# Kernel tail reworked: expert-row loads merged into runs, sample rows summed on the tensor engine, final add and output stores signalled per half tile

A Trainium2 kernel in raw Bass, reviewed for correctness before it was run.

## The reference

~~~python
import math
import jax, jax.numpy as jnp
from jax import lax
import numpy as np
D_MODEL = 1024
BATCH = 1
SEQ = 512
DEPTH = 1
DEC_BATCH = 8
DEC_SEQ = 4
PAST_LEN = 1024
PAGE_SIZE = 128
HEAD_DIM = 64
CONV_CH = D_MODEL // 4
WINDOWS = (128, 512, 2048)
DILATIONS = (1, 4, 16)
N_DIL_GROUPS = len(WINDOWS)
HEADS_PER_GROUP = (D_MODEL - CONV_CH) // (N_DIL_GROUPS * HEAD_DIM)
N_ATTN_HEADS = N_DIL_GROUPS * HEADS_PER_GROUP
ATTN_WIDTH = N_ATTN_HEADS * HEAD_DIM
N_STEPS = WINDOWS[0] // DILATIONS[0]
N_KEYS = N_STEPS + 1
BLK = 128
CONV_K = 3
N_BUCKETS = 32
MAX_DISTANCE = WINDOWS[-1]
N_EXPERTS = 64
TOP_K = 8
N_ROUTE_GROUPS = 8
TOPK_GROUPS = 4
D_EXPERT = D_MODEL // 4
ROUTED_SCALE = 2.5
MOE_CHUNK = 512
RMS_EPS = 1e-6
N_PROJ = 3 * ATTN_WIDTH + 3 * CONV_CH
kernel_name = 'hymba_dilated_swa_shortconv_moe_step'
def _rmsnorm(x, g):
    xf = x.astype(jnp.float32)
    y = xf * lax.rsqrt(jnp.mean(xf * xf, axis=-1, keepdims=True) + RMS_EPS)
    return (y * g.astype(jnp.float32)).astype(x.dtype)
def _adaln(c, w_ada, b_ada):
    m = jax.nn.silu(c) @ w_ada + b_ada
    return jnp.split(m[:, None, :], 6, axis=-1)
def _t5_bucket(dist):
    max_exact = N_BUCKETS // 2
    df = jnp.maximum(dist, 1).astype(jnp.float32)
    large = max_exact + (jnp.log(df / max_exact) / math.log(MAX_DISTANCE / max_exact)
                         * (N_BUCKETS - max_exact)).astype(jnp.int32)
    large = jnp.minimum(large, N_BUCKETS - 1)
    return jnp.where(dist < max_exact, dist, large)
def _step_bias(rel_bias_g, dil):
    dist = jnp.arange(N_KEYS, dtype=jnp.int32) * dil
    return rel_bias_g[_t5_bucket(dist)].T.astype(jnp.float32)
def _dilated_attn_prompt(q, k, v, bias_k, dil):
    B_, S_, H, dh = q.shape
    L = S_ // dil
    Bd = B_ * dil
    def to_sub(a):
        return a.reshape(B_, L, dil, H, dh).transpose(0, 2, 1, 3, 4).reshape(Bd, L, H, dh)
    qs, ks, vs = to_sub(q), to_sub(k), to_sub(v)
    nb = -(-L // BLK)
    Lp = nb * BLK
    pad_end = Lp - L
    qb = jnp.pad(qs, ((0, 0), (0, pad_end), (0, 0), (0, 0))).reshape(Bd, nb, BLK, H, dh)
    def band(a):
        ap = jnp.pad(a, ((0, 0), (BLK, pad_end), (0, 0), (0, 0)))
        prev = ap[:, :Lp].reshape(Bd, nb, BLK, H, dh)
        cur = ap[:, BLK:].reshape(Bd, nb, BLK, H, dh)
        return jnp.concatenate([prev, cur], axis=2)
    kb, vb = band(ks), band(vs)
    s = jnp.einsum('znqhd,znkhd->znhqk', qb, kb,
                   preferred_element_type=jnp.float32) * (HEAD_DIM ** -0.5)
    qi = jnp.arange(BLK)[:, None]
    kj = jnp.arange(2 * BLK)[None, :]
    step = qi + BLK - kj
    key_sub = jnp.arange(nb)[:, None, None] * BLK - BLK + kj[None]
    valid = (step >= 0)[None] & (step <= N_STEPS)[None] & (key_sub >= 0)
    bias = bias_k[:, jnp.clip(step, 0, N_STEPS)]
    s = jnp.where(valid[None, :, None], s + bias[None, None], -jnp.inf)
    m = jnp.max(s, axis=-1, keepdims=True)
    p = jnp.exp(s - m)
    z = jnp.sum(p, axis=-1, keepdims=True)
    o = jnp.einsum('znhqk,znkhd->znqhd', (p / z).astype(vb.dtype), vb)
    lse = (m + jnp.log(z))[..., 0]
    o = o.reshape(Bd, Lp, H, dh)[:, :L]
    o = o.reshape(B_, dil, L, H, dh).transpose(0, 2, 1, 3, 4).reshape(B_, S_, H, dh)
    lse = lse.transpose(0, 1, 3, 2).reshape(Bd, Lp, H)[:, :L]
    lse = lse.reshape(B_, dil, L, H).transpose(0, 2, 1, 3).reshape(B_, S_, H)
    return o, lse
def _dilated_attn_sample(q, k_new, v_new, k_buf, v_buf, bias_k, dil):
    Wb = k_buf.shape[1]
    T = q.shape[1]
    k_ext = jnp.concatenate([k_buf.astype(k_new.dtype), k_new], axis=1)
    v_ext = jnp.concatenate([v_buf.astype(v_new.dtype), v_new], axis=1)
    idx = Wb + jnp.arange(T)[:, None] - jnp.arange(N_KEYS)[None, :] * dil
    valid = idx >= 0
    idx_c = jnp.maximum(idx, 0)
    kg = k_ext[:, idx_c]
    vg = v_ext[:, idx_c]
    s = jnp.einsum('bthd,btkhd->bhtk', q, kg,
                   preferred_element_type=jnp.float32) * (HEAD_DIM ** -0.5)
    s = jnp.where(valid[None, None], s + bias_k[:, None, :][None], -jnp.inf)
    m = jnp.max(s, axis=-1, keepdims=True)
    p = jnp.exp(s - m)
    z = jnp.sum(p, axis=-1, keepdims=True)
    o = jnp.einsum('bhtk,btkhd->bthd', (p / z).astype(vg.dtype), vg)
    lse = (m + jnp.log(z))[..., 0].transpose(0, 2, 1)
    return o, lse, k_ext[:, -Wb:], v_ext[:, -Wb:]
def _moe(h, w_router, b_router, w_gate_e, w_up_e, w_down_e, w_gate_s, w_up_s, w_down_s):
    B_, T_, D = h.shape
    xt = h.reshape(-1, D)
    n = xt.shape[0]
    scores = jax.nn.sigmoid((xt @ w_router).astype(jnp.float32))
    sel = scores + b_router.astype(jnp.float32)
    grp = sel.reshape(n, N_ROUTE_GROUPS, N_EXPERTS // N_ROUTE_GROUPS)
    grp_score = jnp.sum(lax.top_k(grp, 2)[0], axis=-1)
    _, gidx = lax.top_k(grp_score, TOPK_GROUPS)
    gmask = jnp.any(gidx[..., None] == jnp.arange(N_ROUTE_GROUPS), axis=1)
    emask = jnp.repeat(gmask, N_EXPERTS // N_ROUTE_GROUPS, axis=1)
    _, eidx = lax.top_k(jnp.where(emask, sel, -jnp.inf), TOP_K)
    w = jnp.take_along_axis(scores, eidx, axis=-1)
    w = w / jnp.sum(w, axis=-1, keepdims=True) * ROUTED_SCALE
    gates = jnp.sum(jax.nn.one_hot(eidx, N_EXPERTS, dtype=jnp.float32) * w[..., None], axis=1)
    gates = gates.astype(xt.dtype)
    chunk = min(MOE_CHUNK, n)
    pad = (-n) % chunk
    xp = jnp.pad(xt, ((0, pad), (0, 0))).reshape(-1, chunk, D)
    gp = jnp.pad(gates, ((0, pad), (0, 0))).reshape(-1, chunk, N_EXPERTS)
    def chunk_fn(args):
        xc, gc = args
        a = jnp.einsum('nd,edf->nef', xc, w_gate_e)
        b = jnp.einsum('nd,edf->nef', xc, w_up_e)
        hc = jax.nn.silu(a) * b * gc[..., None]
        return jnp.einsum('nef,efd->nd', hc, w_down_e)
    routed = lax.map(chunk_fn, (xp, gp)).reshape(-1, D)[:n]
    shared = (jax.nn.silu(xt @ w_gate_s) * (xt @ w_up_s)) @ w_down_s
    return (routed + shared).reshape(B_, T_, D)
def _trunk_layer(x, c, conv_prev, attend, rel_bias, norm1_g, norm2_g, w_ada, b_ada, w_in,
                 q_norm_g, k_norm_g, conv_w, w_o, w_router, b_router, w_gate_e, w_up_e,
                 w_down_e, w_gate_s, w_up_s, w_down_s):
    B_, T_, _ = x.shape
    sh1, sc1, g1, sh2, sc2, g2 = _adaln(c, w_ada, b_ada)
    h = _rmsnorm(x, norm1_g) * (1 + sc1) + sh1
    proj = h @ w_in
    A, C = ATTN_WIDTH, CONV_CH
    q, k, v, u_in, gate_b, gate_c = jnp.split(
        proj, [A, 2 * A, 3 * A, 3 * A + C, 3 * A + 2 * C], axis=-1)
    q = _rmsnorm(q.reshape(B_, T_, N_ATTN_HEADS, HEAD_DIM), q_norm_g)
    k = _rmsnorm(k.reshape(B_, T_, N_ATTN_HEADS, HEAD_DIM), k_norm_g)
    v = v.reshape(B_, T_, N_ATTN_HEADS, HEAD_DIM)
    outs, lses, states = [], [], []
    for g in range(N_DIL_GROUPS):
        hs = slice(g * HEADS_PER_GROUP, (g + 1) * HEADS_PER_GROUP)
        bias_k = _step_bias(rel_bias[:, hs], DILATIONS[g])
        o, lse, k_keep, v_keep = attend(g, q[:, :, hs], k[:, :, hs], v[:, :, hs], bias_k)
        outs.append(o)
        lses.append(lse)
        states += [k_keep, v_keep]
    wg = jax.nn.softmax(jnp.stack(lses, axis=0), axis=0)
    attn = jnp.concatenate(
        [(outs[g] * wg[g][..., None].astype(outs[g].dtype)).reshape(B_, T_, -1)
         for g in range(N_DIL_GROUPS)], axis=-1)
    u = gate_c * u_in
    up = jnp.concatenate([conv_prev.astype(u.dtype), u], axis=1)
    conv = sum(conv_w[j] * up[:, j:j + T_] for j in range(CONV_K))
    conv_out = gate_b * conv
    x = x + g1 * (jnp.concatenate([attn, conv_out], axis=-1) @ w_o)
    h2 = _rmsnorm(x, norm2_g) * (1 + sc2) + sh2
    x = x + g2 * _moe(h2, w_router, b_router, w_gate_e, w_up_e, w_down_e,
                      w_gate_s, w_up_s, w_down_s)
    states.append(up[:, -(CONV_K - 1):])
    return x, states
def setup_inputs(seed: int = 0) -> dict:
    key = jax.random.key(seed)
    ks = jax.random.split(key, 40)
    f32 = jnp.float32
    def nrm(k, shape, s):
        return jax.random.normal(k, shape, f32) * s
    wbs = [min(w, PAST_LEN) for w in WINDOWS]
    cshape = lambda wb: (DEPTH, DEC_BATCH, wb, HEADS_PER_GROUP, HEAD_DIM)
    return {
        'x_prompt': nrm(ks[0], (BATCH, SEQ, D_MODEL), 1.0),
        'x_sample': nrm(ks[1], (DEC_BATCH, DEC_SEQ, D_MODEL), 1.0),
        'c_prompt': nrm(ks[2], (BATCH, D_MODEL), 1.0),
        'c_sample': nrm(ks[3], (DEC_BATCH, D_MODEL), 1.0),
        'cache_k_w128': nrm(ks[4], cshape(wbs[0]), 1.0),
        'cache_v_w128': nrm(ks[5], cshape(wbs[0]), 1.0),
        'cache_k_w512': nrm(ks[6], cshape(wbs[1]), 1.0),
        'cache_v_w512': nrm(ks[7], cshape(wbs[1]), 1.0),
        'cache_k_w2048': nrm(ks[8], cshape(wbs[2]), 1.0),
        'cache_v_w2048': nrm(ks[9], cshape(wbs[2]), 1.0),
        'state_conv': nrm(ks[10], (DEPTH, DEC_BATCH, CONV_K - 1, CONV_CH), 1.0),
        'rel_bias': nrm(ks[11], (N_BUCKETS, N_ATTN_HEADS), 0.5),
        'norm1_g': 1.0 + nrm(ks[12], (DEPTH, D_MODEL), 0.01),
        'norm2_g': 1.0 + nrm(ks[13], (DEPTH, D_MODEL), 0.01),
        'w_ada': nrm(ks[14], (DEPTH, D_MODEL, 6 * D_MODEL), 0.5 * D_MODEL ** -0.5),
        'b_ada': nrm(ks[15], (DEPTH, 6 * D_MODEL), 0.02),
        'w_in': nrm(ks[16], (DEPTH, D_MODEL, N_PROJ), D_MODEL ** -0.5),
        'q_norm_g': 1.0 + nrm(ks[17], (DEPTH, HEAD_DIM), 0.01),
        'k_norm_g': 1.0 + nrm(ks[18], (DEPTH, HEAD_DIM), 0.01),
        'conv_w': nrm(ks[19], (DEPTH, CONV_K, CONV_CH), CONV_K ** -0.5),
        'w_o': nrm(ks[20], (DEPTH, ATTN_WIDTH + CONV_CH, D_MODEL), (ATTN_WIDTH + CONV_CH) ** -0.5),
        'w_router': nrm(ks[21], (DEPTH, D_MODEL, N_EXPERTS), D_MODEL ** -0.5),
        'b_router': nrm(ks[22], (DEPTH, N_EXPERTS), 0.01),
        'w_gate_e': nrm(ks[23], (DEPTH, N_EXPERTS, D_MODEL, D_EXPERT), D_MODEL ** -0.5),
        'w_up_e': nrm(ks[24], (DEPTH, N_EXPERTS, D_MODEL, D_EXPERT), D_MODEL ** -0.5),
        'w_down_e': nrm(ks[25], (DEPTH, N_EXPERTS, D_EXPERT, D_MODEL), D_EXPERT ** -0.5),
        'w_gate_s': nrm(ks[26], (DEPTH, D_MODEL, D_EXPERT), D_MODEL ** -0.5),
        'w_up_s': nrm(ks[27], (DEPTH, D_MODEL, D_EXPERT), D_MODEL ** -0.5),
        'w_down_s': nrm(ks[28], (DEPTH, D_EXPERT, D_MODEL), D_EXPERT ** -0.5),
    }
def reference(x_prompt, x_sample, c_prompt, c_sample, cache_k_w128, cache_v_w128,
              cache_k_w512, cache_v_w512, cache_k_w2048, cache_v_w2048, state_conv,
              rel_bias, norm1_g, norm2_g, w_ada, b_ada, w_in, q_norm_g, k_norm_g, conv_w,
              w_o, w_router, b_router, w_gate_e, w_up_e, w_down_e, w_gate_s, w_up_s,
              w_down_s):
    layer_w = (norm1_g, norm2_g, w_ada, b_ada, w_in, q_norm_g, k_norm_g, conv_w, w_o,
               w_router, b_router, w_gate_e, w_up_e, w_down_e, w_gate_s, w_up_s, w_down_s)
    caches_k = (cache_k_w128, cache_k_w512, cache_k_w2048)
    caches_v = (cache_v_w128, cache_v_w512, cache_v_w2048)
    def prompt_attend(g, q, k, v, bias_k):
        o, lse = _dilated_attn_prompt(q, k, v, bias_k, DILATIONS[g])
        keep = min(WINDOWS[g], k.shape[1])
        return o, lse, k[:, -keep:], v[:, -keep:]
    yp = x_prompt
    states_p = []
    for l in range(DEPTH):
        conv0 = jnp.zeros((yp.shape[0], CONV_K - 1, CONV_CH), yp.dtype)
        yp, st = _trunk_layer(yp, c_prompt, conv0, prompt_attend, rel_bias,
                              *[w[l] for w in layer_w])
        states_p.append(st)
    ys = x_sample
    states_s = []
    for l in range(DEPTH):
        def sample_attend(g, q, k, v, bias_k, l=l):
            return _dilated_attn_sample(q, k, v, caches_k[g][l], caches_v[g][l],
                                        bias_k, DILATIONS[g])
        ys, st = _trunk_layer(ys, c_sample, state_conv[l], sample_attend, rel_bias,
                              *[w[l] for w in layer_w])
        states_s.append(st)
    sp = [jnp.stack([states_p[l][i] for l in range(DEPTH)]) for i in range(7)]
    ss = [jnp.stack([states_s[l][i] for l in range(DEPTH)]) for i in range(7)]
    k128_p, v128_p, k512_p, v512_p, k2048_p, v2048_p, conv_p = sp
    k128_s, v128_s, k512_s, v512_s, k2048_s, v2048_s, conv_s = ss
    return (yp, ys, k128_p, v128_p, k512_p, v512_p, k2048_p, v2048_p, conv_p,
            k128_s, v128_s, k512_s, v512_s, k2048_s, v2048_s, conv_s)
_drawn_inputs = setup_inputs
def setup_inputs(seed=0):
    import zlib
    import numpy as np
    out = dict(_drawn_inputs(seed))
    spreads = {}
    factors = {}
    for name, (base, spread) in spreads.items():
        noise = np.random.default_rng([zlib.crc32(name.encode()), seed]).standard_normal(out[name].shape)
        drawn = base * np.exp(spread * noise) if base else spread * noise
        out[name] = __import__('jax').numpy.asarray(drawn.astype(out[name].dtype))
    for name, factor in factors.items():
        out[name] = (out[name] * factor).astype(out[name].dtype)
    return out
~~~

## The kernel before

This version passed the check below.

Parts that the change does not touch are left out, as marked.

~~~python
from contextlib import ExitStack
import numpy as np
import concourse.bass as bass
from concourse import mybir
F32 = mybir.dt.float32
BF16 = mybir.dt.bfloat16
I32 = mybir.dt.int32
ALU = mybir.AluOpType
ACT = mybir.ActivationFunctionType
AX = mybir.AxisListType.X
P = 128
D = 1024
KD = D // P
SEQ = 512
DIL = 4
PT_ = SEQ // DIL
B = 8
T = 4
NS = B * T
NTOK = SEQ + NS
TILES = 5
SAMPLE = 4
ORDER = [4, 0, 1, 2, 3]
TAIL = [0, 1, 2, 3, 4]
G = 3
H = 4
DH = 64
GW = H * DH
AW = G * GW
CC = 256
TOP = 8
NE = 64
FE = 256
NPROJ = 3 * AW + 3 * CC
WB = (128, 512, 1024)
DILS = (1, 4, 16)
STEPS = 128
NEG = -1.0e30
EPS = 1e-6
SEC = 6 * D
ADA_W = 2048
ADA_R = SEC // ADA_W
ADA_C = ADA_W // 512
PJ_W = 384
WO_W = (384, 384, 256)
RING = 3
KB = 3
VB = 7
SLOT = KD * PJ_W
NVEC = 9
VL = 2 * P
KEYS = (128, 128, 64)
SEG = tuple(k + NS for k in KEYS)
SOFF = (0, SEG[0], SEG[0] + SEG[1])
SW = sum(SEG)
HROW = D + 2 * NE
ET = 3
ROLES = 16
QUART = NE // ROLES
CAPS = (160, 128, 128) + (96,) * 5 + (64,) * 8
UNIT = 64
EXTRA = 6
NU = ROLES * EXTRA
ITERS = QUART + EXTRA
FAR = 1024.0
PLACES = (((1, 0, 128, 0),),
# ... lines 67 to 76 left out
NT = len(PLACES)
# ... lines 78 to 80 left out
SERVED = []
for _t in range(NT):
    SERVED += sorted({c for c, _, _, _ in PLACES[_t]} - set(SERVED))
BEGUN = [min(t for t in range(NT) if any(p[0] == c for p in PLACES[t])) for c in SERVED]
ENDED = [max(t for t in range(NT) if any(p[0] == c for p in PLACES[t])) for c in SERVED]
WB_N = 4
GROUPS = ((0, 1, 2), (3, 4, 5), (6, 7, 8), (9, 10))
SLOT_STEP = {1: (2, 0), 4: (3, 0), 6: (0, 1), 9: (1, 1)}
XB_N = 4
YB_N = 3
# ... lines 91 to 98 left out
CST = {}
# ... lines 100 to 105 left out
CSTW = _off
# ... lines 107 to 182 left out
KSEG = (((0, 0, 256), (1, 256, 384)), ((1, 0, 128), (2, 128, 384)))
# ... lines 184 to 194 left out
KN_OUT, KOUT = row_writes()
WIDE = [(g, b) for g in (1, 2) for b in range(B)]
VUNITS = [WIDE[0]]
# ... lines 198 to 200 left out
SPV = []
for _g, _b in VUNITS:
    SPV.append((SPV[-1] if SPV else 0) + (T if _g else 1))
COPY_ROWS = (32, 128, 256)
COPY_UNITS = (1, 2, 3, 4, 5, 6, 7, 30, 32, 34)
COPY_STEPS = range(4, 18, 2)
CONV = 2
HALF = SEQ // 2
CONV_PARTS = 4
# ... lines 210 to 228 left out
def build(nc, a, out):
# ... lines 230 to 233 left out
    mods_d = nc.dram_tensor("mods_d", [1 + B, SEC], F32, kind="Internal").ap()
    new_d = nc.dram_tensor("new_d", [3, NS, AW], F32, kind="Internal").ap()
    bias_d = nc.dram_tensor("bias_d", [G * H, NVEC * VL], F32, kind="Internal").ap()
    h2_d = nc.dram_tensor("h2_d", [NTOK, HROW], F32, kind="Internal").ap()
    own_d = nc.dram_tensor("own_d", [NTOK * TOP, D], F32, kind="Internal").ap()
    none_d = nc.dram_tensor("none_d", [YB_N, D], F32, kind="Internal").ap()
# ... lines 240 to 248 left out
    with ExitStack() as ctx:
        mem = ctx.enter_context(nc.sbuf_tensor("mem", [P, 53100], F32))
# ... lines 251 to 265 left out
        def sem(name):
            return ctx.enter_context(nc.semaphore(name))
# ... lines 268 to 315 left out
        cst = tensor(CSTW)
        def const(name, parts=P, w=None):
            o, width = CST[name]
            return cst[0:parts, o:o + (w or width)]
# ... lines 320 to 332 left out
        st = tensor(G, P)
        stn = at(m_kn + 4 * PJ_W, G, P, parts=NS)
        ts = tensor(SW)
        sp = tensor(SW)
        spT = at(m_kn + 2 * PJ_W, 2 * G, P)
        wr = at(m_smp + 6 * D, KD, NE)
        br = tensor(NE)
# ... lines 340 to 345 left out
        sg = at(m_cv, 2, NTOK)
        wd = at(m_hT, 2, D)
        shared_t = [at(m_vr + 512 * i, 512) for i in range(2)]
        RW = TILES * NE
        r_sc, r_sel, r_ma, r_mr, r_m, r_g, r_pos, r_t8, r_gt, r_eq = (at(m_vr + RW * i, RW) for i in range(10))
        m_r = m_vr + 10 * RW
        r_gs, r_rank, r_gmb = (at(m_r + 40 * i, 40) for i in range(3))
        r_den = at(m_r + 120, TILES)
        r_cnt, r_nt, r_incl, r_base, r_cmp = (at(m_r + 128 + NE * i, NE) for i in range(5))
        r_top = at(m_r + 128 + 5 * NE, TILES, 8)
        g2 = [at(m_ring + 8 * D, D), at(m_vr + 6 * RW + TILES * ROLES * ITERS, D)]
        r_mb = r_m.bitcast(BF16)[:, 0:RW]
        e_cmp, e_ge = r_mr[0:NE, 0:NE], r_sel[0:NE, 0:NU]
        e_late = at(m_vr + 2 * RW, TILES, NU)
        pos = at(m_vr + 6 * RW, TILES, ROLES * ITERS)
        rT = at(m_vr + 8 * RW, TILES * P, parts=NE)
        m_j = m_cv + 2 * NTOK
        e_pick, e_from = at(m_j, ROLES * ITERS, parts=NE), at(m_j + ROLES * ITERS, ROLES * ITERS, parts=NE)
        e_key = at(m_r + 128 + 2 * P, NE, parts=NE)
        upperb, onesb = (at(m_r + 490 + NE * i, NE).bitcast(BF16) for i in range(2))
        e_kcol, e_rank, e_cap, e_over, e_units, e_end, e_base, e_iters = (
            at(m_r + 4 * i, 1, parts=NE) for i in range(8))
        e_steps = at(m_r + 32, 3, parts=NE)
        e_small = at(m_r + 40, QUART + EXTRA, parts=NE)
        prior = [at(m_j + 2 * ROLES * ITERS + TILES * 96 * i, TILES, 96) for i in range(2)]
        r_gd = at(m_j + 2 * ROLES * ITERS + 2 * TILES * 96, TILES, 2 * NE)
        xg = [at(m_att, HROW), at(m_att + HROW, HROW), at(m_kn, HROW), at(m_qk + 3 * D, HROW)]
        xT = at(m_qk + 5440, KD, P)
        yo = [at(m_cv + D * i, D) for i in range(YB_N)]
        sge, hh = at(m_vr, FE), at(m_vr + FE, FE)
        he = at(m_kn + HROW, 2, P)
        oneh = at(m_smp + 6 * D, TILES * ET * P // 2).bitcast(BF16).rearrange("p (k n) -> p k n", k=TILES)
        m_gu, m_dn = (m_hT, m_smp, m_ring, m_ring + 4 * D), (m_smp + 4 * D, m_mod, m_mod + 2 * D, m_qk)
        wgu = [at(m, 2, KD, FE) for m in m_gu]
        wdn = [at(m, 2, D) for m in m_dn]
        back = [at(m, D) for m in [m_ring + D * i for i in range(8)] + [m_hT + 2 * D + D * i for i in range(6)] + [
            m_qk + 5440, m_vr + D] + [m_kn + D * i for i in range(18)]]
        stack = at(m_vr + 2 * D, NS)
        def row_of(j, e):
            if TAIL[j] != SAMPLE:
                return back[TOP * j + e]
            return back[TOP * j + e // 4][NS * (e % 4):NS * (e % 4 + 1), :]
        meta = tensor(ROLES * ITERS + 8, parts=1).bitcast(I32)
        slotb = tensor(8).bitcast(BF16)
        ix, iy = (tensor(n).bitcast(I32) for n in (NT, NT))
        im_none, im_part = tensor(NT), tensor(ET)
        gd = [tensor(2) for _ in range(NT)]
        pb = [ctx.enter_context(nc.psum_tensor(f"pb{i}", [P, 512], F32)) for i in range(8)]
        s_cst, s_tables, s_in, s_x = sem("s_cst"), sem("s_tables"), sem("s_in"), sem("s_x")
        s_ring = [sem(f"s_ring{i}") for i in range(len(ring))]
        s_set, s_csig, s_cs = sem("s_set"), sem("s_csig"), sem("s_cs")
        s_cT = sem("s_cT")
        s_bmm, s_bev, s_bvw, s_ts = sem("s_bmm"), sem("s_bev"), sem("s_bvw"), sem("s_ts")
        s_ada, s_msb, s_modw = sem("s_ada"), sem("s_msb"), sem("s_modw")
        s_g1 = sem("s_g1")
        s_m1, s_m2, s_wr = sem("s_m1"), sem("s_m2"), sem("s_wr")
        s_ss1, s_var1, s_sd1 = sem("s_ss1"), sem("s_var1"), sem("s_sd1")
        s_h, s_hTp, s_hT = sem("s_h"), sem("s_hTp"), sem("s_hT")
        s_pj, s_sq, s_var, s_sd, s_pjq, s_kn, s_pjv, s_cmul = (sem(n) for n in (
            "s_pj", "s_sq", "s_var", "s_sd", "s_pjq", "s_kn", "s_pjv", "s_cmul"))
        s_part = sem("s_part")
# ... lines 407 to 419 left out
        s_caches, s_newrows = sem("s_caches"), sem("s_newrows")
        s_vm, s_mask, s_fold = sem("s_vm"), sem("s_mask"), sem("s_fold")
        s_ss2, s_var2, s_sd2, s_h2, s_h2p, s_h2T = (sem(n) for n in (
            "s_ss2", "s_var2", "s_sd2", "s_h2", "s_h2p", "s_h2T"))
        s_h2w = [sem(f"s_h2w{i}") for i in range(2)]
        s_lg, s_rz, s_sc, s_su, s_sg, s_hs, s_ysh, s_M, s_G, s_gw, s_rT, s_meta = (
            sem(n) for n in ("s_lg", "s_rz", "s_sc", "s_su", "s_sg", "s_hs", "s_ysh", "s_M", "s_G", "s_gw",
                             "s_rT", "s_meta"))
        s_route, s_pick = sem("s_route"), sem("s_pick")
        s_take = sem("s_take")
        s_g2, s_j = sem("s_g2"), sem("s_j")
        s_oneh, s_im, s_ix, s_tp, s_xa, s_xd, s_gc, s_gu, s_si, s_hm, s_th, s_ht, s_dn, s_ya, s_yd, s_pair, s_sum = (
            sem(n) for n in ("s_oneh", "s_im", "s_ix", "s_tp", "s_xa", "s_xd", "s_gc", "s_gu", "s_si",
                             "s_hm", "s_th", "s_ht", "s_dn", "s_ya", "s_yd", "s_pair", "s_sum"))
        s_yo = [sem(f"s_yo{i}") for i in range(YB_N)]
        s_ga = [sem(f"s_ga{i}") for i in range(XB_N)]
        s_wgu, s_wdn = ([sem(f"s_w{q}{i}") for i in range(WB_N)] for q in ("gu", "dn"))
        s_lrow, s_fin, s_yout = sem("s_lrow"), sem("s_fin"), sem("s_yout")
        s_yf = s_ring[0:2 * TILES]
        block = ctx.enter_context(nc.Block())
        items, slots_of = ring_items()
        def previous_in_slot(n):
            same = [m for m in range(n) if slots_of[m] == slots_of[n]]
            return same[-1] if same else None
        landed = []
        for n, (kind, i) in enumerate(items):
            before = previous_in_slot(n)
            landed.append((0 if before is None else landed[before]) + 16)
        copies = []
        for caches, dsts in ((k_cache, k_sample), (v_cache, v_sample)):
            for g in range(G):
                per = (B, 2, 1)[g]
                for b in range(0, B, per):
                    dst = dsts[g][0, b:b + per].rearrange("b w h d -> b (w h d)")[:, 0:(WB[g] - T) * GW]
                    src = caches[g][0, b:b + per].rearrange("b w h d -> b (w h d)")[:, T * GW:]
                    copies.append((dst.rearrange("b (x n) -> x b n", x=COPY_ROWS[g]),
                                   src.rearrange("b (x n) -> x b n", x=COPY_ROWS[g])))
        def ring_uses(kind, i):
            return items.index((kind, i))
        def ada_after(c):
            return 3 if c < 6 else 1
        def tok(j):
            return slice(P * j, P * j + (NS if j == SAMPLE else P))
        def nt(j):
            return NS if j == SAMPLE else P
        def every(row, k):
# ... lines 466 to 474 left out
        def _(eng):
# ... lines 476 to 482 left out
            for r in range(DIL):
                eng.dma_start(x_t[:, r, :], xp[r]).then_inc(s_x, 16)
            eng.dma_start(x_t[0:NS, SAMPLE, :], xs).then_inc(s_x, 16)
            for n, (kind, i) in enumerate(items):
                if previous_in_slot(n) is not None:
# ... lines 488 to 505 left out
                else:
                    dst = slot[:, 0:KD * FE].rearrange("p (k n) -> p k n", k=KD)
                    src = a["w_gate_s" if kind == "sgate" else "w_up_s"].rearrange("z (p k) n -> p (z k) n", p=P)
                eng.dma_start(dst, src).then_inc(s_ring[slots_of[n]], 16)
            for j, tt in enumerate(ORDER):
                eng.wait_ge(s_h2, j + 1)
                eng.dma_start(h2_d[tok(tt), 0:D], h2_row[j][0:nt(tt), :]).then_inc(s_h2w[j % 2], 16)
            eng.wait_ge(s_G, 1)
            eng.wait_ge(s_j, 10)
# ... lines 515 to 558 left out
                for q in range(ROLES):
                    gate_up_free(q, i)
                    e = expert(q, i)
                    load_gu(q, e)
                    if q:
                        down_free(q - 1, i)
                        load_dn(q - 1, older)
                    older = e
                down_free(ROLES - 1, i)
                load_dn(ROLES - 1, older)
            eng.wait_ge(s_gu, NT * groups)
            eng.dma_start(wd, a["w_down_s"].rearrange("z (k p) n -> p (z k) n", p=P)).then_inc(s_cst, 16)
            eng.wait_ge(s_dn, 2 * NT * groups)
            for b in range(XB_N):
                eng.wait_ge(s_ga[b], 16 * filled(b, XB_N)[1] * groups + 16)
            for b in range(YB_N):
                eng.wait_ge(s_yo[b], 16 * filled(b, YB_N)[1] * groups + 16)
            for j, tt in enumerate(TAIL):
                for e in range(TOP):
                    eng.dma_start(row_of(j, e), own_rows[tok(tt), e, :]).then_inc(s_yf[2 * j + e // 4], 16)
            eng.wait_ge(s_caches, 16 * len(copies))
            eng.wait_ge(s_newrows, 16 * 6)
        @block.gpsimd
        def _(eng):
            eng.memset(relb[:], 1.0).then_inc(s_set, 1)
            eng.dma_start(ohp[:], a["k_ohp"]).then_inc(s_tables, 16)
            eng.dma_start(ohs[:], a["k_ohs"]).then_inc(s_tables, 16)
            eng.dma_start(sel[:], a["k_sel"].rearrange("q (g t p) -> q g t p", g=G, t=T)).then_inc(s_tables, 16)
            eng.wait_ge(s_set, 1)
            eng.dma_start(relb[0:32, :], a["rel_bias"]).then_inc(s_tables, 16)
            eng.dma_start(gq[:], a["q_norm_g"].to_broadcast([P, DH])).then_inc(s_tables, 16)
            eng.dma_start(gk[:], a["k_norm_g"].to_broadcast([P, DH])).then_inc(s_tables, 16)
            eng.dma_start(br[:], a["b_router"].to_broadcast([P, NE])).then_inc(s_tables, 16)
            eng.wait_ge(s_bev, 5)
            eng.dma_start(bias_d, bv[:]).then_inc(s_bvw, 16)
            def mods_out(r):
                for c in range(ADA_C):
                    c0 = ADA_W * r + 512 * c
# ... lines 597 to 622 left out
            for n in range(G * B):
# ... lines 624 to 626 left out
                w = KEYS[g]
                rows = k_cache[g][0, b].rearrange("(l r) h d -> l (r h d)", r=DILS[g])
                eng.dma_start(k_buf[n % KB][0:w, 0:(GW if g == 0 else D)], rows[0:w, 0:(GW if g == 0 else D)]
                              ).then_inc(s_kq[n % KB], 16)
# ... lines 631 to 684 left out
            eng.tensor_tensor(r_gd[:, :, NE:2 * NE], prior[0][:, :, 32:96],
                              const("tok8").unsqueeze(2).to_broadcast([P, TILES, NE]), ALU.add).then_inc(s_j, 1)
            eng.wait_ge(s_gw, 32)
            eng.wait_ge(s_set, 1 + 3)
            def gather(t):
                eng.indirect_dma_start(out=xg[t % XB_N][:], out_offset=None, in_=h2_d,
                                       in_offset=bass.IndirectOffsetOnAxis(ap=ix[:, t:t + 1], axis=0),
                                       bounds_check=NTOK - 1, oob_is_err=False).then_inc(s_ga[t % XB_N], 16)
            def scatter(t):
                eng.indirect_dma_start(out=own_d, out_offset=bass.IndirectOffsetOnAxis(ap=iy[:, t:t + 1], axis=0),
                                       in_=yo[t % YB_N][:], in_offset=None,
                                       bounds_check=NTOK * TOP - 1, oob_is_err=False).then_inc(s_yo[t % YB_N], 16)
            for b in range(YB_N):
                eng.dma_start(none_d[b:b + 1, :], cst[0:1, 0:D]).then_inc(s_yo[b], 16)
# ... lines 699 to 734 left out
        def _(eng):
# ... lines 736 to 753 left out
            for j in range(TILES):
                if j:
                    eng.wait_ge(s_ss1, j)
                eng.activation(junk1[0:nt(j), :], x_t[0:nt(j), j, :], ACT.Square,
                               accum_out=ss1[0:nt(j), j:j + 1]).then_inc(s_ss1, 1)
            eng.wait_ge(s_var1, 2)
            eng.activation(rs1, ss1, ACT.Sqrt).then_inc(s_sd1, 1)
            for j, tt in enumerate(ORDER):
                for half in range(2):
                    eng.wait_ge(s_hTp, 2 * j + half + 1)
                    n = nt(tt)
                    eng.activation(hT[:, 4 * half:4 * half + 4, tok(tt)],
# ... lines 766 to 844 left out
            for u in range(18):
# ... lines 846 to 867 left out
                if 1 <= u <= 16:
# ... lines 869 to 876 left out
                    eng.activation(pT_t[i][:, 512:768], pb[5][:, 0:256], ACT.Copy).then_inc(s_T, 1)
            eng.wait_ge(s_fold, len(WIDE))
            for hh in range(2):
                o = pb[7][DH * hh:DH * (hh + 1), 0:384].rearrange("p (q s n) -> p s q n", q=6, s=2)[:, hh]
# ... lines 881 to 891 left out
            def square(j):
# ... lines 893 to 896 left out
                eng.activation(junk[0:nt(tt), :], x_t[0:nt(tt), tt, :], ACT.Square,
                               accum_out=ss2[0:nt(tt), tt:tt + 1]).then_inc(s_ss2, 1)
            def root(j):
                tt = ORDER[j]
                eng.wait_ge(s_var2, j + 1)
                eng.activation(rs2[0:nt(tt), tt:tt + 1], ss2[0:nt(tt), tt:tt + 1], ACT.Sqrt).then_inc(s_sd2, 1)
            def h2_evac(j):
                tt = ORDER[j]
                n = nt(tt)
                for half in range(2):
                    eng.wait_ge(s_h2p, 2 * j + half + 1)
                    eng.activation(h2T[:, 4 * half:4 * half + 4, tok(tt)],
                                   pb[2 + half][:, 0:4 * n].rearrange("p (k n) -> p k n", k=4),
# ... lines 910 to 946 left out
                    eng.activation(sge, pb[t % 2][:, 0:FE], ACT.Silu).then_inc(s_si, 1)
                def h_evac(t):
                    eng.wait_ge(s_th, NT * i + t + 1)
                    eng.activation(he, pb[6][:, 0:2 * P].rearrange("p (f n) -> p f n", f=2), ACT.Copy).then_inc(s_ht, 1)
                def y_evac(t):
                    eng.wait_ge(s_dn, 2 * NT * i + 2 * t + 1)
                    eng.wait_ge(s_yo[t % YB_N], 16 * filled(t, YB_N)[1] * i + 16 * filled(t, YB_N)[0] + 16)
                    eng.activation(yo[t % YB_N][:, 0:512], pb[2][:, :], ACT.Copy).then_inc(s_ya, 1)
                for t in range(NT):
                    if t:
                        h_evac(t - 1)
                    gate(t)
                    x_evac(NT * i + t + 1)
                    if t:
                        y_evac(t - 1)
                h_evac(NT - 1)
                y_evac(NT - 1)
            for j, tt in enumerate(TAIL):
                eng.wait_ge(s_fin, j + 1)
                eng.dma_start(ys if tt == SAMPLE else yp[tt], x_t[0:nt(tt), tt, :]).then_inc(s_yout, 16)
            eng.wait_ge(s_yout, 16 * TILES)
        @block.tensor
        def _(eng):
            ident, flip = const("ident"), const("flip")
            def turn(dst, src, parts):
                return eng.transpose(dst, src, ident[0:parts, 0:parts])
            def ring_in(n):
                eng.wait_ge(s_ring[slots_of[n]], landed[n])
            eng.wait_ge(s_cst, 16)
            eng.wait_ge(s_cs, 1)
            for k in range(KD):
                last = turn(pb[6][:, 9 * k:9 * k + 9], csig[:, P * k:P * (k + 1)], 9)
            last.then_inc(s_cT, 1)
            turn(pb[6][:, 192:211], rows19[:, 0:P], 19)
            turn(pb[6][:, 211:230], rows19[:, P:CC], 19)
            turn(pb[6][:, 230:230 + KD], rows8[:, :], KD).then_inc(s_cT, 1)
            def ada(i):
                n = ring_uses("ada", i)
                r, k = i // KD, i % KD
                bank = pb[4 + r % 2]
                if k == 0:
                    for c in range(ADA_C):
                        q = ADA_C * r + c
                        eng.matmul(bank[32 * c:32 * c + 32, :], lhsT=ident[0:SEC // 512, q:q + 1].to_broadcast([SEC // 512, 32]),
                                   rhs=b_rows[:, :], start=True, stop=False)
                ring_in(n)
                for c in range(ADA_C):
                    mm = eng.matmul(bank[32 * c:32 * c + 32, :], lhsT=cT[:, k, :], rhs=ring[slots_of[n]][:, 512 * c:512 * c + 512],
                                    start=False, stop=(k == KD - 1))
                mm.then_inc(s_ada, 1)
            eng.wait_ge(s_tables, 16 * 7)
            for q in range(9):
# ... lines 999 to 1001 left out
                if q < 5:
                    w = 512 if q < 4 else 256
                    mm = eng.matmul(pb[q % 4][c0:c0 + G * H, 0:w], lhsT=relb[:], rhs=ohp[:, 512 * q:512 * q + w],
                                    start=True, stop=True)
                else:
                    mm = eng.matmul(pb[q % 4][c0:c0 + G * H, 0:SW], lhsT=relb[0:32, :], rhs=ohs[:, SW * (q - 5):SW * (q - 4)],
                                    start=True, stop=True)
                mm.then_inc(s_bmm, 1)
            eng.wait_ge(s_csig, 3)
# ... lines 1011 to 1043 left out
            def qk_turn(z):
# ... lines 1045 to 1049 left out
                for m in range(3):
# ... lines 1051 to 1053 left out
                    else:
                        last = turn(to, rows, n)
                last.then_inc(s_qkp, 1)
            for c in range(8):
                n = ring_uses("proj", c)
# ... lines 1059 to 1103 left out
            for g in range(G):
                turn(pb[7][:, SOFF[g]:SOFF[g] + KEYS[g]], st[0:KEYS[g], g, :], KEYS[g])
                last = turn(pb[7][:, SOFF[g] + KEYS[g]:SOFF[g] + SEG[g]], stn[:, g, :], NS)
            last.then_inc(s_snew, 1)
            eng.wait_ge(s_cmul, 2)
            eng.wait_ge(s_snT, 3)
# ... lines 1110 to 1129 left out
            for u in range(18):
# ... lines 1131 to 1159 left out
                if u == 1:
                    eng.wait_ge(s_smx, 2)
                    for g in range(G):
                        last = turn(pb[7][0:KEYS[g], P * g:P * (g + 1)], sp[:, SOFF[g]:SOFF[g] + KEYS[g]], P)
                    last.then_inc(s_sPTp, 1)
                if u == 2:
                    eng.wait_ge(s_sPT, 1)
                    for g in range(G):
                        last = turn(pb[7][0:NS, P * g:P * (g + 1)], sp[:, SOFF[g] + KEYS[g]:SOFF[g] + SEG[g]], P)
                    last.then_inc(s_sPTp, 1)
                if u == 3:
                    eng.wait_ge(s_sPT, 2)
# ... lines 1172 to 1267 left out
            def served(lo, hi):
                at_ = NE if lo == 0 else 0
                eng.matmul(pb[7][at_:at_ + 1, P:P + hi - lo], lhsT=const("iotacol", parts=NE), rhs=e_pick[:, lo:hi],
                           start=True, stop=True).then_inc(s_route, 1)
            def places():
                eng.wait_ge(s_rT, 1)
# ... lines 1274 to 1331 left out
            with eng.Fori(0, groups) as i:
# ... lines 1333 to 1348 left out
                def down(t):
                    weights(t, s_wdn, 16)
                    eng.wait_ge(s_ht, NT * i + t + 1)
                    for half in range(2):
                        eng.wait_ge((s_ya, s_yd)[half], NT * i + t + 1)
                        for f in range(2):
                            for c, lo, hi in blocks(t):
                                mm = eng.matmul(pb[2 + half][lo:hi, :], lhsT=he[:, f, lo:hi],
                                                rhs=wdn[SERVED.index(c) % WB_N][:, f, 512 * half:512 * half + 512],
                                                start=(f == 0), stop=(f == 1))
                        mm.then_inc(s_dn, 1)
# ... lines 1360 to 1368 left out
                    x_turn(n % XB_N, 16 * filled(n, XB_N)[1] * (i if n else i + 1) + 16 * filled(n, XB_N)[0] + 16)
                    if t:
                        down(t - 1)
                    if t in SLOT_STEP:
                        g, later = SLOT_STEP[t]
                        slots(4 * (i + later) + g, g)
                h_turn(NT - 1)
                down(NT - 1)
            def shared_down(u):
                tt, half = TAIL[u // 2], u % 2
                if u >= 8:
                    eng.wait_ge(s_ysh, u - 7)
                for f in range(2):
                    eng.matmul(pb[u % 8][0:nt(tt), :], lhsT=hs[:, f, tok(tt)], rhs=wd[:, f, 512 * half:512 * half + 512],
                               start=(f == 0), stop=False)
            def expert_sum(j):
                n, banks = nt(TAIL[j]), [pb[(2 * j + half) % 8] for half in range(2)]
                if TAIL[j] == SAMPLE:
                    eng.wait_ge(s_pair, 4 * (TILES - 1) + 1)
                    for half in range(2):
                        eng.matmul(banks[half][0:n, :], lhsT=stack, rhs=back[TOP * j][:, 512 * half:512 * half + 512],
                                   start=False, stop=True).then_inc(s_sum, 1)
                else:
                    for e in range(0, TOP, 2):
                        eng.wait_ge(s_pair, (TOP * j + e) // 2 + 1)
                        for half in range(2):
                            mm = eng.matmul(banks[half][0:n, :], lhsT=ident[0:n, 0:n],
                                            rhs=row_of(j, e)[:, 512 * half:512 * half + 512], start=False,
                                            stop=(e == TOP - 2))
                            if e == TOP - 2:
                                mm.then_inc(s_sum, 1)
            eng.wait_ge(s_ya, NT * groups + 1)
            eng.wait_ge(s_yd, NT * groups + 1)
            eng.wait_ge(s_cst, 32)
            for u in range(8):
                shared_down(u)
            for j in range(TILES):
                if j == 2:
                    shared_down(8)
                    shared_down(9)
                expert_sum(j)
        @block.vector
        def _(eng):
# ... lines 1412 to 1426 left out
            eng.wait_ge(s_bmm, 10)
            eng.tensor_tensor(ts[:], pb[7][:, 0:SW], const("smask"), ALU.add).then_inc(s_ts, 1)
            eng.wait_ge(s_ss1, TILES)
            eng.tensor_scalar(ss1, ss1, 1.0 / D, EPS, ALU.mult, ALU.add).then_inc(s_var1, 1)
            eng.wait_ge(s_sd1, 1)
            link(eng.reciprocal(rs1, rs1))
            for j, tt in enumerate(ORDER):
                n = nt(tt)
                if j >= 2:
                    eng.wait_ge(s_hTp, 2 * j - 2)
                eng.tensor_scalar(xn[j % 2][0:n, :], x_t[0:n, tt, :], rs1[0:n, tt:tt + 1], None, ALU.mult).then_inc(s_h, 1)
            eng.wait_ge(s_hTp, 2 * TILES + 1)
            rows_of = pb[5][:, :].rearrange("p (j c r) -> p j c r", j=4, c=ADA_C)
            for a_ in range(2):
                ks = slice(4 * a_, 4 * a_ + 4)
                eng.tensor_copy(shT[:, ks, :], rows_of[:, :, a_, 0:1 + B])
                last = eng.scalar_tensor_tensor(out=scT[:, ks, :], in0=rows_of[:, :, 2 + a_, 0:1 + B], scalar=1.0,
                                                in1=g1col[:, ks].unsqueeze(2).to_broadcast([P, 4, 1 + B]), op0=ALU.add,
                                                op1=ALU.mult)
            last.then_inc(s_m1, 1)
            eng.wait_ge(s_m1, 1)
            eng.wait_ge(s_hT, 2)
# ... lines 1449 to 1478 left out
            for c in range(8):
                for j, tt in enumerate(ORDER if c < 6 else range(3)):
# ... lines 1481 to 1488 left out
                    if z < 20:
# ... lines 1490 to 1508 left out
                        gain = (gq if c < 2 else gk)[0:n, :].unsqueeze(1).to_broadcast([n, 6, DH])
                        eng.tensor_tensor(rows, rows, gain, ALU.mult).then_inc(s_kn, 1)
                    elif z == 30:
                        link(eng.memset(upP[:, :, 0:2], 0.0))
# ... lines 1513 to 1565 left out
            link(eng.tensor_tensor(sp[:], pb[7][:, 0:SW], ts[:], ALU.add))
            eng.tensor_reduce(snm, sp[:], AX, ALU.max, negate=True).then_inc(s_smx, 1)
            eng.wait_ge(s_snT, 4)
            link(eng.reciprocal(srz, szs))
# ... lines 1570 to 1580 left out
            for u in range(18):
# ... lines 1582 to 1599 left out
                if u < 16:
                    eng.wait_ge(s_add, u + 1)
                    eng.tensor_reduce(nmx[:, i:i + 1], sc_t[i][:], AX, ALU.max, negate=True).then_inc(s_mx, 1)
                if u >= 2:
                    mask(u - 2)
# ... lines 1605 to 1700 left out
            link(eng.tensor_scalar(e_small[:, 0:8], iota[:, 0:8], float(UNIT), e_over, ALU.mult, ALU.is_lt))
            eng.tensor_reduce(e_units, e_small[:, 0:8], AX, ALU.add).then_inc(s_pick, 1)
            link(eng.tensor_tensor(r_g, r_sc, r_mb, ALU.mult))
            link(eng.tensor_reduce(r_den, r3(r_g), AX, ALU.add))
# ... lines 1705 to 1742 left out
            def one_hot(g, i, n):
                if not isinstance(n, int) or n:
                    eng.wait_ge(s_im, n)
                for j, t in enumerate(GROUPS[g]):
                    for c, lo, hi, p0 in PLACES[t]:
                        at_ = bass.ds(ITERS * c + i, 1) if not isinstance(i, int) else slice(ITERS * c + i, ITERS * c + i + 1)
                        last = eng.tensor_tensor(oneh[:, :, P * j + lo:P * j + hi], pos[:, :, at_].to_broadcast([P, TILES, hi - lo]),
                                                 const("place")[:, p0:p0 + hi - lo].unsqueeze(1).to_broadcast([P, TILES, hi - lo]),
                                                 ALU.is_equal)
                last.then_inc(s_oneh, 1)
            def link_rows(ins, count):
                ins.then_inc(s_lrow, 1)
                eng.wait_ge(s_lrow, count)
            def rows(g, n):
                eng.wait_ge(s_im, n + 1)
                w, t0 = len(GROUPS[g]), GROUPS[g][0]
# ... lines 1759 to 1769 left out
            def taken(t, i):
# ... lines 1771 to 1773 left out
                for c, lo, hi, _ in PLACES[t]:
                    at_ = bass.ds(ITERS * c + i, 1) if not isinstance(i, int) else slice(ITERS * c + i, ITERS * c + i + 1)
                    e = eng.value_load(meta[0:1, at_], min_val=0, max_val=NE - 1)
                    last = eng.tensor_copy(gd[t][lo:hi, :].unsqueeze(1), cols[lo:hi, bass.ds(e, 1), :])
                last.then_inc(s_take, 1)
                eng.wait_ge(s_take, taken_)
                eng.scalar_tensor_tensor(out=iy[:, t:t + 1], in0=im_none[:, t:t + 1], scalar=float(4 * TOP),
                                         in1=gd[t][:, 1:2], op0=ALU.mult, op1=ALU.add).then_inc(s_gc, 1)
            def shared_mul(f):
# ... lines 1783 to 1789 left out
            one_hot(0, 0, 0)
            rows(0, 0)
            one_hot(1, 0, 1)
            shared_mul(0)
            rows(1, 1)
            shared_mul(1)
            taken(0, 0)
# ... lines 1797 to 1799 left out
            with eng.Fori(0, groups) as i:
# ... lines 1801 to 1807 left out
                                             ).then_inc(s_hm, 1)
                def y_evac(t):
                    eng.wait_ge(s_dn, 2 * NT * i + 2 * t + 2)
                    eng.wait_ge(s_yo[t % YB_N], 16 * filled(t, YB_N)[1] * i + 16 * filled(t, YB_N)[0] + 16)
                    eng.tensor_copy(yo[t % YB_N][:, 512:D], pb[3][:, :]).then_inc(s_yd, 1)
                for t in range(NT):
                    n = (t + 1) % NT
                    if t in SLOT_STEP:
                        g, later = SLOT_STEP[t]
                        one_hot(g, i + later if later else i, 4 * (i + later) + g)
                    taken(n, i if n else i + 1)
                    gated(t)
                    x_evac(NT * i + t + 1)
                    if t:
                        y_evac(t - 1)
                    if t in SLOT_STEP:
                        rows(g, 4 * (i + later) + g)
                y_evac(NT - 1)
            link(eng.tensor_reduce(stack, const("ident").rearrange("p (q m) -> p m q", q=P // NS), AX, ALU.add))
            eng.wait_ge(s_g2, 16 * (T + 1))
            def pairs_of(j):
                for e in range(0, TOP, 4):
                    h = 2 * j + e // 4
                    eng.wait_ge(s_yf[h], 16 * (slots_of.count(h) + 4))
                    if TAIL[j] != SAMPLE:
                        for into, other in ((e, e + 1), (e + 2, e + 3)):
                            eng.tensor_tensor(row_of(j, into), row_of(j, into), row_of(j, other), ALU.add).then_inc(s_pair, 1)
                if TAIL[j] == SAMPLE:
                    eng.tensor_tensor(back[TOP * j], back[TOP * j], back[TOP * j + 1], ALU.add).then_inc(s_pair, 1)
            def finish(j):
                tt = TAIL[j]
                n, s = nt(tt), int(tt == SAMPLE)
                for half in range(2):
                    u, cols = 2 * j + half, slice(512 * half, 512 * half + 512)
                    eng.wait_ge(s_sum, u + 1)
                    eng.tensor_tensor(shared_t[u % 2][0:n, :], pb[u % 8][0:n, :], g2[s][0:n, cols], ALU.mult
                                      ).then_inc(s_ysh, 1)
                    eng.wait_ge(s_ysh, u + 1)
                    last = eng.tensor_tensor(x_t[0:n, tt, cols], x_t[0:n, tt, cols], shared_t[u % 2][0:n, :], ALU.add)
                    if half == 0:
                        link(last)
                last.then_inc(s_fin, 1)
                eng.wait_ge(s_fin, j + 1)
            for j in range(TILES):
                pairs_of(j)
                if j:
                    finish(j - 1)
            finish(TILES - 1)
_OUTS = ([(1, SEQ, D), (B, T, D)] + [(1, 1, min(w, SEQ), H, DH) for w in (128, 128, 512, 512, 2048, 2048)]
         + [(1, 1, 2, CC)] + [(1, B, min(w, 1024), H, DH) for w in (128, 128, 512, 512, 2048, 2048)]
         + [(1, B, 2, CC)])
def kernel(**inputs):
    import concourse.bacc as bacc
    from concourse.bass_utils import run_bass_kernel_spmd
    nc = bacc.Bacc("TRN2", target_bir_lowering=False, num_devices=1)
    arrays = {n: np.ascontiguousarray(x) for n, x in inputs.items()}
    arrays.update(constants())
    aps = {}
    feeds = {}
    for n, x in arrays.items():
        feeds[f"in_{n}"] = x
        aps[n] = nc.dram_tensor(f"in_{n}", x.shape, mybir.dt.from_np(x.dtype), kind="ExternalInput").ap()
    outs = [nc.dram_tensor(f"out_{i}", s, F32, kind="ExternalOutput").ap() for i, s in enumerate(_OUTS)]
    build(nc, aps, outs)
    r = run_bass_kernel_spmd(nc, [feeds], core_ids=[0])
    return tuple(r.results[0][f"out_{i}"] for i in range(len(_OUTS)))
~~~

## The change

The change shortens the tail after the expert loop. Where the row buffers in `back` are adjacent, one DMA now fetches several expert rows per token instead of one DMA per row. The sample tile's two stacked buffers go straight into PSUM through two accumulating matmuls, which removes a vector add. Each 512-column half of an output tile is stored as soon as it is finished, and the vector engine interleaves the pair sums of one tile with the finish of the previous one.

~~~diff
--- before.py
+++ after.py
@@ -377,15 +377,25 @@
         oneh = at(m_smp + 6 * D, TILES * ET * P // 2).bitcast(BF16).rearrange("p (k n) -> p k n", k=TILES)
         m_gu, m_dn = (m_hT, m_smp, m_ring, m_ring + 4 * D), (m_smp + 4 * D, m_mod, m_mod + 2 * D, m_qk)
         wgu = [at(m, 2, KD, FE) for m in m_gu]
         wdn = [at(m, 2, D) for m in m_dn]
-        back = [at(m, D) for m in [m_ring + D * i for i in range(8)] + [m_hT + 2 * D + D * i for i in range(6)] + [
-            m_qk + 5440, m_vr + D] + [m_kn + D * i for i in range(18)]]
+        back_at = [m_ring + D * i for i in range(8)] + [m_hT + 2 * D + D * i for i in range(6)] + [
+            m_qk + 5440, m_vr + D] + [m_kn + D * i for i in range(18)]
+        back = [at(m, D) for m in back_at]
         stack = at(m_vr + 2 * D, NS)
         def row_of(j, e):
             if TAIL[j] != SAMPLE:
                 return back[TOP * j + e]
             return back[TOP * j + e // 4][NS * (e % 4):NS * (e % 4 + 1), :]
+        def row_runs(j, h):
+            runs = []
+            for e in range(4 * h, 4 * h + 4):
+                n = TOP * j + e
+                if TAIL[j] != SAMPLE and runs and back_at[n] == back_at[n - 1] + D:
+                    runs[-1] = (runs[-1][0], runs[-1][1] + 1)
+                else:
+                    runs.append((e, 1))
+            return runs
         meta = tensor(ROLES * ITERS + 8, parts=1).bitcast(I32)
         slotb = tensor(8).bitcast(BF16)
         ix, iy = (tensor(n).bitcast(I32) for n in (NT, NT))
         im_none, im_part = tensor(NT), tensor(ET)
@@ -434,8 +444,9 @@
         s_yo = [sem(f"s_yo{i}") for i in range(YB_N)]
         s_ga = [sem(f"s_ga{i}") for i in range(XB_N)]
         s_wgu, s_wdn = ([sem(f"s_w{q}{i}") for i in range(WB_N)] for q in ("gu", "dn"))
         s_lrow, s_fin, s_yout = sem("s_lrow"), sem("s_fin"), sem("s_yout")
+        s_stack = sem("s_stack")
         s_yf = s_ring[0:2 * TILES]
         block = ctx.enter_context(nc.Block())
         items, slots_of = ring_items()
         def previous_in_slot(n):
@@ -573,10 +584,13 @@
                 eng.wait_ge(s_ga[b], 16 * filled(b, XB_N)[1] * groups + 16)
             for b in range(YB_N):
                 eng.wait_ge(s_yo[b], 16 * filled(b, YB_N)[1] * groups + 16)
             for j, tt in enumerate(TAIL):
-                for e in range(TOP):
-                    eng.dma_start(row_of(j, e), own_rows[tok(tt), e, :]).then_inc(s_yf[2 * j + e // 4], 16)
+                for h in range(2):
+                    for e, n in row_runs(j, h):
+                        rows = row_of(j, e) if n == 1 else at(back_at[TOP * j + e], n, D)
+                        eng.dma_start(rows, own_rows[tok(tt), e, :] if n == 1 else own_rows[tok(tt), e:e + n, :]
+                                      ).then_inc(s_yf[2 * j + h], 16)
             eng.wait_ge(s_caches, 16 * len(copies))
             eng.wait_ge(s_newrows, 16 * 6)
         @block.gpsimd
         def _(eng):
@@ -961,11 +975,13 @@
                         y_evac(t - 1)
                 h_evac(NT - 1)
                 y_evac(NT - 1)
             for j, tt in enumerate(TAIL):
-                eng.wait_ge(s_fin, j + 1)
-                eng.dma_start(ys if tt == SAMPLE else yp[tt], x_t[0:nt(tt), tt, :]).then_inc(s_yout, 16)
-            eng.wait_ge(s_yout, 16 * TILES)
+                for half in range(2):
+                    cols = slice(512 * half, 512 * half + 512)
+                    eng.wait_ge(s_fin, 2 * j + half + 1)
+                    eng.dma_start((ys if tt == SAMPLE else yp[tt])[:, cols], x_t[0:nt(tt), tt, cols]).then_inc(s_yout, 16)
+            eng.wait_ge(s_yout, 16 * 2 * TILES)
         @block.tensor
         def _(eng):
             ident, flip = const("ident"), const("flip")
             def turn(dst, src, parts):
@@ -1383,12 +1399,16 @@
                                start=(f == 0), stop=False)
             def expert_sum(j):
                 n, banks = nt(TAIL[j]), [pb[(2 * j + half) % 8] for half in range(2)]
                 if TAIL[j] == SAMPLE:
-                    eng.wait_ge(s_pair, 4 * (TILES - 1) + 1)
+                    for h in range(2):
+                        eng.wait_ge(s_yf[2 * j + h], 16 * (slots_of.count(2 * j + h) + 4))
+                    eng.wait_ge(s_stack, 1)
                     for half in range(2):
-                        eng.matmul(banks[half][0:n, :], lhsT=stack, rhs=back[TOP * j][:, 512 * half:512 * half + 512],
-                                   start=False, stop=True).then_inc(s_sum, 1)
+                        for h in range(2):
+                            mm = eng.matmul(banks[half][0:n, :], lhsT=stack,
+                                            rhs=back[TOP * j + h][:, 512 * half:512 * half + 512], start=False, stop=(h == 1))
+                        mm.then_inc(s_sum, 1)
                 else:
                     for e in range(0, TOP, 2):
                         eng.wait_ge(s_pair, (TOP * j + e) // 2 + 1)
                         for half in range(2):
@@ -1822,19 +1842,17 @@
                         y_evac(t - 1)
                     if t in SLOT_STEP:
                         rows(g, 4 * (i + later) + g)
                 y_evac(NT - 1)
-            link(eng.tensor_reduce(stack, const("ident").rearrange("p (q m) -> p m q", q=P // NS), AX, ALU.add))
+            eng.tensor_reduce(stack, const("ident").rearrange("p (q m) -> p m q", q=P // NS), AX, ALU.add
+                              ).then_inc(s_stack, 1)
             eng.wait_ge(s_g2, 16 * (T + 1))
-            def pairs_of(j):
-                for e in range(0, TOP, 4):
+            def pairs_of(j, e):
+                if TAIL[j] != SAMPLE:
                     h = 2 * j + e // 4
-                    eng.wait_ge(s_yf[h], 16 * (slots_of.count(h) + 4))
-                    if TAIL[j] != SAMPLE:
-                        for into, other in ((e, e + 1), (e + 2, e + 3)):
-                            eng.tensor_tensor(row_of(j, into), row_of(j, into), row_of(j, other), ALU.add).then_inc(s_pair, 1)
-                if TAIL[j] == SAMPLE:
-                    eng.tensor_tensor(back[TOP * j], back[TOP * j], back[TOP * j + 1], ALU.add).then_inc(s_pair, 1)
+                    eng.wait_ge(s_yf[h], 16 * (slots_of.count(h) + len(row_runs(j, e // 4))))
+                    for into, other in ((e, e + 1), (e + 2, e + 3)):
+                        eng.tensor_tensor(row_of(j, into), row_of(j, into), row_of(j, other), ALU.add).then_inc(s_pair, 1)
             def finish(j):
                 tt = TAIL[j]
                 n, s = nt(tt), int(tt == SAMPLE)
                 for half in range(2):
@@ -1842,17 +1860,16 @@
                     eng.wait_ge(s_sum, u + 1)
                     eng.tensor_tensor(shared_t[u % 2][0:n, :], pb[u % 8][0:n, :], g2[s][0:n, cols], ALU.mult
                                       ).then_inc(s_ysh, 1)
                     eng.wait_ge(s_ysh, u + 1)
-                    last = eng.tensor_tensor(x_t[0:n, tt, cols], x_t[0:n, tt, cols], shared_t[u % 2][0:n, :], ALU.add)
-                    if half == 0:
-                        link(last)
-                last.then_inc(s_fin, 1)
-                eng.wait_ge(s_fin, j + 1)
+                    eng.tensor_tensor(x_t[0:n, tt, cols], x_t[0:n, tt, cols], shared_t[u % 2][0:n, :], ALU.add
+                                      ).then_inc(s_fin, 1)
+                    eng.wait_ge(s_fin, u + 1)
             for j in range(TILES):
-                pairs_of(j)
+                pairs_of(j, 0)
                 if j:
                     finish(j - 1)
+                pairs_of(j, 4)
             finish(TILES - 1)
 _OUTS = ([(1, SEQ, D), (B, T, D)] + [(1, 1, min(w, SEQ), H, DH) for w in (128, 128, 512, 512, 2048, 2048)]
          + [(1, 1, 2, CC)] + [(1, B, min(w, 1024), H, DH) for w in (128, 128, 512, 512, 2048, 2048)]
          + [(1, B, 2, CC)])
~~~

## The check

The check is the build for the chip, then a run in the instruction-level simulator with its race detector on. The run must end, and the outputs must be finite and agree with the reference within bounds. The ways it can end:

A. it passes
B. a data race: two accesses to the same memory (SBUF, PSUM or DRAM) that nothing orders, a PSUM bank conflict among them
C. a semaphore race: a wait that different increments can meet, or an increment or clear that is not ordered with a wait and can change what the wait sees
D. deadlock or hang: instructions wait on each other for ever, whether the build finds the cycle, the simulator stops, or the run times out
E. NaN or inf turns up in an output or on the way
F. wrong values: finite, but they differ from the reference by more than the check allows
G. a read of memory that was never written or still holds another tile's data, or an access out of bounds
H. the build refuses the kernel: no space, an operand or instruction that the hardware rules do not allow, or a check of the builder such as low-precision accumulation
I. the chip stops the program with an error

## The review, before the run

**Merged loads, counts.** `back_at` holds the same 34 offsets as before.
- Tiles 0, 2 and 3 are eight adjacent rows each, so `row_runs` gives one run of 4 per half.
- Tile 1 half 0 is rows 8 to 11, one run. Half 1 is rows 12 and 13 joined, then `m_qk + 5440`, then `m_vr + D`: three runs unless some offsets happen to touch, and touching rows may be merged safely.
- The sample tile short-circuits on `TAIL[j] != SAMPLE`, so `back_at[32..39]` is never indexed out of range. It yields four single runs per half.

The vector wait `16 * (slots_of.count(h) + len(row_runs(j, e // 4)))` calls the same function as the issuer. The tensor wait for the sample uses `+ 4`, matching four DMAs on each of `s_yf[8]` and `s_yf[9]`. Every wait is for the full total, so a partial completion cannot satisfy it.

**Merged loads, shapes.** `at(back_at[...], n, D)` is [128, n, 1024] and `own_rows[tok(tt), e:e + n, :]` is [128, n, 1024]. A run is at most 16 KiB per partition. The bytes written are those of the old DMAs, behind the same `s_gu`, `s_dn`, `s_ga` and `s_yo` waits, so reuse of the expert-loop buffers is ordered as before.

**Pair sums.** Only tiles 0 to 3 increment `s_pair`, four times each, in the order e = 0, 2, 4, 6. The tensor wait `(TOP * j + e) // 2 + 1` asks for 4j+1 to 4j+4, which fits. Splitting `pairs_of` keeps that order.

**Sample sum.** The old code added `back[33]` into `back[32]` and ran one matmul. Now both buffers are multiplied by `stack` with `start=False`, and `stop` comes on the second. `shared_down(8)` and `shared_down(9)` opened pb[0] and pb[1], so both matmuls accumulate. All four 32-row blocks of each buffer are filled by DMA. `s_sum` still rises once per half, 10 in total. `stack` reaches the tensor engine through `s_stack`; no later vector instruction reads it, so dropping `link` there is harmless. `stack` at `m_vr + 2 * D` starts exactly where `back[15]` ends and stays clear of `shared_t` and `g2[1]`.

**Deadlock.**
- `finish(0)` follows `pairs_of(1, 0)` and needs `expert_sum(0)`, which needs only tile 0's four pairs.
- `pairs_of(1, 4)` comes after it and releases `expert_sum(1)`.
- `shared_down(8)` and `shared_down(9)` then need `s_ysh` 1 and 2, both from `finish(0)`.
- Tiles 2 and 3 repeat the pattern. The sample needs only DMA and `s_stack`.

No cycle was found.

**PSUM banks.** pb[0] and pb[1] are rewritten only after `s_ysh` shows the vector read finished. While the vector engine reads one half's bank, the tensor engine writes another.

**Final add and stores.** `s_fin` rises once per half, 10 in total. The vector engine waits `u + 1` after each add, which also protects `shared_t[u % 2]` two steps later. The scalar engine waits `2 * j + half + 1` and stores exactly those columns, while the other half's write is disjoint. `s_yout` expects 16 * 10 for ten stores.

**Python scope.** The new locals `h`, `rows` and `cols` shadow nothing visible. The vector function `rows` lives in another block.

**Numerics.** Only the order of fp32 additions for the sample rows changes.

**Least trusted place.** `(ys if tt == SAMPLE else yp[tt])[:, cols]` needs `ys` to be two-dimensional, and its definition is not shown. The old code stored `x_t[0:32, 4, :]` to `ys` directly and loaded `xs` the same way. Elsewhere the code reshapes DMA sides to equal shapes (`k_sel`, `w_down_s`), so [32, 1024] is by far the likeliest. The extra semaphore is a smaller risk: the Trainium skill overview gives 256 on the core, of which some are reserved. The visible names stay below that, though some declarations are hidden.

Chances: A 0.88, B 0.03, C 0.01, D 0.01, E 0.01, F 0.02, G 0.01, H 0.03, I 0.00.

Forecast: A.

## The result

The version passed the check. It also gave the right result on a Trainium2 chip.

## Which parts matter

Each of these was run through the same check:

- the change without its part at lines 965 to 967 (from `eng.wait_ge(s_fin, j + 1)`) of the kernel before: failed with a data race ("RaceCondition: Single-core race (core 0) / WRITE(mem) without proper synchronization with prior op READ(mem) that updates s_yout to 16, but this WRITE only waited on s_yout >= 0. The prior op is SDMA packets on HWDGE queue of Activation (qActDynamicHW) engines 0,1,2,3,4,5,6,7,8,9,10,11,12,13,14,15 (#65 on engine 0). / Prior Instruction I-2109 : ACT DMACopy wait:S[s_fin]>=1 out=[dt.float32@out_0_set:[[4096, 128], [1, 1024]]] in=[dt.float32@mem_set+43396:[[53100, 128], [1, 1024]]] queue=qActDynamicHW mode=Copy oob_is_err=True cce_op=AluOpType.bypass single")
- the change without its part at lines 1387 to 1390 (from `eng.wait_ge(s_pair, 4 * (TILES - 1) + 1)`) of the kernel before: deadlocked ("DeadlockException: Deadlock detected! / simulate(): machine quiescent with 15 timeline(s) still parked — deadlock: /   core 0 I-2125: parked on SemWait { wait: SyncWait { sync_type: semaphore, id: 250, ant_name: Some("s_fin"), wait_mode: sem_ge_imm, wait_value: Some(9), wait_reg: None }, receive_overhead_ns: 4 }")
- the change without its part at lines 1826 to 1855 (from `link(eng.tensor_reduce(stack, const("ident").rearrange("p (q m) -> p m`) of the kernel before: deadlocked ("DeadlockException: Deadlock detected! / simulate(): machine quiescent with 50 timeline(s) still parked — deadlock: /   core 0 I-2109: parked on SemWait { wait: SyncWait { sync_type: semaphore, id: 250, ant_name: Some("s_fin"), wait_mode: sem_ge_imm, wait_value: Some(1), wait_reg: None }, receive_overhead_ns: 4 }")

## Why

**Load counts.** The loads raise `s_yf[2 * j + h]` once per run. The vector engine waits for `16 * (slots_of.count(h) + len(row_runs(j, e // 4)))`. Both sides call `row_runs`, so the total is the same whatever the offsets are.

Tile 0, rows 0 to 7 of `back_at`, is one run of four per half, so one increment of 16 on top of the ring's own.

The run with lines 1826 to 1855 left as before shows the coupling. The old vector code opens `pairs_of(0)` with a wait for `16 * (slots_of.count(h) + 4)`. The new issuer adds only 16 there, so that wait is never met. `finish(0)` stands later in the vector's code and is never reached. The scalar engine's first tail wait, `s_fin` at 1, is the parked wait the tool printed.

The opposite slip, four loads with a wait for one, could let the add start before all rows land (not run).

**Sample sum.** Only tiles 0 to 3 now raise `s_pair`, four times each, 16 in all. The tensor engine instead waits for both `s_yf` totals and for `s_stack`. The sample keeps four single-row DMAs per half, because `TAIL[j] != SAMPLE` fails first in `row_runs`, so `+ 4` is right.

The run that kept the old `eng.wait_ge(s_pair, 4 * (TILES - 1) + 1)` asks for 17 and deadlocked:
- On the tensor engine the wait stands before the sample matmuls, which raise `s_sum` to 9 and 10.
- On the vector engine `finish(TILES - 1)` waits for `s_sum` at 9 before its first add.
- On the scalar engine the store of tile 4, half 0, waits for `s_fin` at 2 * 4 + 0 + 1 = 9, the value printed.

So scalar waits for vector, vector for tensor, and tensor for an increment that nobody gives.

**Accumulation.** `shared_down(8)` and `shared_down(9)` start pb[0] and pb[1] with `start=(f == 0)`. Both sample matmuls per half use `start=False`. The Trainium skill's PSUM page says that a matmul without the first flag adds where the written bit is set, so the two buffers sum there. `start=True` on the first would have dropped the shared part (not run).

**Bank order.** The bank rewrite waits for `s_ysh` 1 and 2 from `finish(0)`. That call follows `pairs_of(1, 0)` and, from the tensor engine, needs `expert_sum(0)` but not `expert_sum(1)`, so this wait closes no cycle.

**Stores.** `s_fin` now rises after each half, ten times. Each store waits for `2 * j + half + 1` and reads only its own `cols`.

With the old scalar part kept, the tile 0 store waited for `S[s_fin]>=1` and read all 1024 columns. That count now means only that half 0 is done. The add for half 1 then writes columns the store is reading, and the detector reported a write with no ordering after that read. The writing instruction is not printed; the half 1 add is the one that fits the code.

**Scratch reuse.** `eng.wait_ge(s_fin, u + 1)` follows each add, so `shared_t[u % 2]` is free when its turn comes again. `stack` covers `m_vr` + 2048 to 2080. `back[15]` ends at 2048 and `g2[1]` begins at 2720, so dropping `link` exposes no later overlapping write.

**Not settled.** No run leaves out the merged loads, the `s_stack` wait or the new order of `pairs_of` by themselves. The two deadlock messages name one parked wait each out of 15 and 50 timelines. Nothing shown measures speed.

## On a chip

The version also gave the right result on a Trainium2 chip, but one right run does not exclude an ordering fault that shows only under other timing. The Trainium skill's DMA page says that several DMAs in flight on one semaphore can meet an intermediate count before one has fully landed. By the code, the `s_yf` waits ask for the full total of the DMAs issued on each semaphore, so they do not depend on such a count.

## The review in hindsight

The forecast of a pass was right. The deciding step was matching increments to waits on each side: "The vector wait `16 * (slots_of.count(h) + len(row_runs(j, e // 4)))` calls the same function as the issuer", "Only tiles 0 to 3 increment `s_pair`, four times each", and "`s_fin` rises once per half, 10 in total".

The three runs with a part left out each broke at least one of these matches. Two ended in deadlock and one in a race between a store's read and an unordered write, by the code the half 1 add, which agrees with that analysis.

The place it trusted least, the rank of `ys`, rests on a definition that is left out, and the passing check closes it. No real flaw appears in the argument.

## What to carry to other kernels

When a change alters how many increments a semaphore gets, or what one increment means, recount every wait on it on every engine. Here an old wait for four loads, or for a seventeenth pair, could never be met and the kernel deadlocked. When a signal moves from a whole tile to half a tile, every consumer must narrow what it touches or wait for more: an old store of the full tile raced with a write, by the code the second half's add. Deriving the issued count and the awaited count from one function helps to keep the two equal; a count written by hand, such as the sample's `+ 4` here, still has to be checked against the issuer.
